# A change to a kernel

A Trainium2 kernel in raw Bass. Each change is traced through the code before it is run; then its result is given, and at the end why.

## The inputs

From the reference program:

~~~python
D_MODEL = 1024
BATCH = 1
SEQ = 128
DEPTH = 1
DEC_BATCH = 1
DEC_SEQ = 512
PAST_LEN = 128
GRID_W = 64
H_A = D_MODEL // 128
DK_A = 64
DV_A = 64
H_B = D_MODEL // 256
DQK_B = 64
DV_B = 128
A_QK = H_A * DK_A
A_V = H_A * DV_A
B_QK = H_B * 2 * DQK_B
B_V = H_B * DV_B
MIX_WIDTH = A_V + B_V
IN_SIZES = (A_QK, A_QK, A_V, A_V, 2 * H_A, 2 * H_A, B_QK, B_QK, B_V)
IN_COLS = 2 * A_QK + 2 * A_V + 4 * H_A + 2 * B_QK + B_V
CONV_K = 5
CHUNK = 64
Q_BLOCK = 128
D_FF = ((8 * D_MODEL // 3 + 127) // 128) * 128
N_MOD = 9
ROPE_THETA = 10000.0
ROPE_AXIS_DIM = DQK_B // 2
ROPE_PAIRS = ROPE_AXIS_DIM // 2
EPS = 1e-6
kernel_name = 'hybrid_deltanet_diffattn_prefix_dit_step'
~~~

The reference program's inputs, by name, type and shape:

~~~text
x_prompt: float32 [1, 128, 1024]
x_sample: float32 [1, 512, 1024]
cache_diff_k: float32 [1, 1, 128, 4, 2, 64]
cache_diff_v: float32 [1, 1, 128, 4, 128]
state_delta: float32 [1, 1, 2, 8, 64, 64]
c: float32 [1, 1024]
c_ctx: float32 [1024]
w_ada: float32 [1, 1024, 9216]
b_ada: float32 [1, 9216]
norm_ffn1: float32 [1, 1024]
w_ffn1_in: float32 [1, 1024, 5632]
w_ffn1_out: float32 [1, 2816, 1024]
norm_mix: float32 [1, 1024]
w_in: float32 [1, 1024, 3616]
conv_w: float32 [1, 5, 1536]
a_log: float32 [1, 2, 8]
dt_bias: float32 [1, 2, 8]
delta_norm: float32 [1, 64]
lambda_q1: float32 [1, 64]
lambda_k1: float32 [1, 64]
lambda_q2: float32 [1, 64]
lambda_k2: float32 [1, 64]
diff_norm: float32 [1, 128]
w_out: float32 [1, 1024, 1024]
norm_ffn2: float32 [1, 1024]
w_ffn2_in: float32 [1, 1024, 5632]
w_ffn2_out: float32 [1, 2816, 1024]
norm_final: float32 [1024]
~~~

## The kernel

This version passes the check below. Parts that the changes do not touch are left out, as marked.

~~~python
import math
from contextlib import ExitStack
import numpy as np
import concourse.bass as bass
from concourse import mybir
F32 = mybir.dt.float32
F32R = mybir.dt.float32r
ALU = mybir.AluOpType
ACT = mybir.ActivationFunctionType
AX = mybir.AxisListType
P = 128
D = 1024
KD = D // P
TC, TS = 128, 512
T = TC + TS
NT = T // P
HT = T // 2
DFF = 2816
NJ = DFF // P
HA, DK = 8, 64
HB = 4
NMOD = 9
CONV = 5
EPS = 1e-6
LAM_INIT = 0.8 - 0.6 * math.exp(-0.3 * 0)
LEVELS = [1, 2, 4, 8, 16, 32, 64]
COL_DEC = 2048
NDB = 4 * HA
COL_B = COL_DEC + NDB
# ... lines 30 to 35 stand in the diff
ROUNDS = [(2 * NT + 3 - c) // 4 for c in range(4)]
PE_C, DVE_C, POOL_C = 3, 6, 2
# ... lines 38 to 43 stand in the diff
    return x[(slice(None), bass.ds(j, 1)) + (rest or (slice(None),))].rearrange("p a b -> p (a b)")
def halves(x):
    return x.rearrange("p (a b) -> p a b", a=2)
def heads4(x, n):
    return x.rearrange("p (h n) -> p h n", n=n)
def spread(x, n):
    return x[:, :, None].broadcast_to([x.shape[0], x.shape[1], n])
N_IN, N_OUT = 2 * NJ, NJ
FFN_TILES = N_IN + N_OUT
TILE_FFN = [0, FFN_TILES + 28 + 8]
TILE_WIN = FFN_TILES
TILE_WBV = TILE_WIN + 24
TILE_WOUT = TILE_WIN + 28
PAIR = 2 * P
# ... lines 58 to 60 left out
def shape_constants():
    i = np.arange(P)
    ident = np.eye(P)
# ... lines 64 to 68 left out
    after, before = (i[:, None] < i[None, :]) * 1.0, (i[:, None] > i[None, :]) * 1.0
    level, sides = [], []
    for b in LEVELS:
        half = (i // b) % 2
# ... lines 73 to 84 left out
class Chain:
    def __init__(self, eng, sem):
        self.eng, self.sem, self.n, self.reg, self.m = eng, sem, 0, None, 0
    def link(self, ins):
        ins.then_inc(self.sem, 1)
        self.m += 1
        self.wait_back(0)
# ... lines 92 to 94 left out
    def wait_back(self, k):
        at = self.n + self.m - k
        self.eng.wait_ge(self.sem, at if self.reg is None else self.reg + at)
# ... lines 98 to 100 left out
    def done(self, iters):
        assert self.m == self.per, (self.m, self.per)
        self.n, self.m, self.reg = self.n + iters * self.per, 0, None
def hybrid_step(nc, x_prompt, x_sample, cache_diff_k, cache_diff_v, state_delta, c, c_ctx, w_ada, b_ada,
# ... lines 105 to 108 left out
    with ctx:
        def sem(name):
            return ctx.enter_context(nc.semaphore(name))
        def holder(stack):
            return lambda name, shape, dt=F32: stack.enter_context(nc.sbuf_tensor(name, shape, dt))
        sb = holder(ctx)
# ... lines 115 to 120 left out
        with ExitStack() as s:
            h_hi, h_lo = [[holder(s)(f"h_{n}0", [P, 4, T], F32R)] for n in ("hi", "lo")]
# ... lines 123 to 126 left out
        cond = sb("cond", [P, KD, 2])
        ident = sb("ident", [P, P])
        ones_d = sb("ones_d", [P, P])
        cols_a = sb("cols_a", [P, 120])
        cols_b = sb("cols_b", [P, 62])
# ... lines 132 to 137 stand in the diff
        scratch = [sb(f"scratch{i}", [P, T]) for i in range(2)]
        silu_g, act_f = square, scratch
# ... lines 140 to 146 stand in the diff
            tb = holder(s)
            act_hi = tb("act_hi", [P, NJ, T], F32R)
            act_lo = tb("act_lo", [P, NJ, T], F32R)
            ada_ffn = [tb(f"ada_ffn{i}", [P, D]) for i in range(2)]
            ada_acc = tb("ada_acc", [P, 2 * PAIR])
            ada_accs = [ada_acc] + scratch
# ... lines 153 to 161 left out
        dn_col = mb("dn_col", [P, 1])
        with ExitStack() as s:
            tb = holder(s)
# ... lines 165 to 187 left out
            att_q = q_b
        with ExitStack() as s:
            tb = holder(s)
# ... lines 191 to 206 left out
        ps = ctx.enter_context(nc.psum_tensor("ps", [P, 8, 512], F32))
# ... lines 208 to 218 left out
        w_landed = [sem(f"w_landed{i}") for i in range(2)]
        w_hi_ready, w_lo_ready, tile_done = sem("w_hi_ready"), sem("w_lo_ready"), sem("tile_done")
        small_in, x_in = sem("small_in"), sem("x_in")
        ada_landed = [sem(f"ada_landed{i}") for i in range(8)]
        ada_in = [sem(f"ada_in{i}") for i in range(2)]
        ada_read, ada_summed, mods_ready = sem("ada_read"), sem("ada_summed"), sem("mods_ready")
        ada_used, ones_set = sem("ada_used"), sem("ones_set")
        cols_turned, cols_ready, cond_ready = sem("cols_turned"), sem("cols_ready"), sem("cond_ready")
        x_turned, x_copied = sem("x_turned"), sem("x_copied")
# ... lines 228 to 233 stand in the diff
        mix_in, proj_out, conv_ready, conv_silu = sem("mix_in"), sem("proj_out"), sem("conv_ready"), sem("conv_silu")
        pads_set, gate_split, gate_mm, vb_ready = sem("pads_set"), sem("gate_split"), sem("gate_mm"), sem("vb_ready")
        sc_pe, sc_act, sc_dve = sem("scalars_pe"), sem("scalars_act"), sem("scalars_dve")
        l2_sq, l2_mm, l2_var, l2_sd, l2_done = [sem("l2_" + n) for n in ("sq", "mm", "var", "sd", "done")]
        rot_mm, rot_cos, rot_done = sem("rot_mm"), sem("rot_cos"), sem("rot_done")
# ... lines 239 to 246 stand in the diff
        c_pe, c_dve, c_pool = [[sem(f"scan_{n}{b}") for b in range(4)] for n in ("pe", "dve", "pool")]
        o_pe, o_dve, o_act = sem("delta_out_pe"), sem("delta_out_dve"), sem("delta_out_act")
        o_normed, o_scaled, o_hi, o_lo = [sem("delta_out_" + n) for n in ("normed", "scaled", "hi", "lo")]
        y_scaled, y_turned, y_copied = sem("y_scaled"), sem("y_turned"), sem("y_copied")
        block = ctx.enter_context(nc.Block())
        X_BASE = [0, 16]
        SEQ = [1, 3]
        ffn_w = [(w_ffn1_in, w_ffn1_out), (w_ffn2_in, w_ffn2_out)]
        win = w_in[0].rearrange("(k p) n -> p k n", p=P)
        @block.sync
        def _(sp):
# ... lines 258 to 262 left out
            sp.dma_start(ident[:], consts[:, 0:P]).then_inc(small_in, 16)
            for at, src in rows:
                sp.dma_start(rows_a[at:at + src.shape[0], :], src).then_inc(small_in, 16)
            sp.dma_start(rows_b[0:60, :], conv_w[0].rearrange("t (m p) -> (t m) p", p=P)).then_inc(small_in, 16)
            for k in range(2):
                sp.dma_start(rows_b[60:61, k * DK:(k + 1) * DK], delta_norm).then_inc(small_in, 16)
            sp.dma_start(rows_b[61:62, :], diff_norm).then_inc(small_in, 16)
            sp.dma_start(x_tok[:, 0, :], x_prompt[0]).then_inc(x_in, 16)
# ... lines 271 to 280 stand in the diff
                col = i * PAIR + 2 * KD * P
                src = ada_v[:, 4 * q:4 * q + 4, col:col + PAIR] if isinstance(i, int) else \
                    ada_v[:, 4 * q:4 * q + 4, bass.ds(col, PAIR)]
                sp.dma_start(ada_ffn[q][:].rearrange("p (k n) -> p k n", k=4), src).then_inc(ada_in[q], 16)
            def w_load(n, s, src, first=False):
                if not first:
                    sp.wait_ge(w_lo_ready, n - 1)
                sp.dma_start(w_raw[s][:].rearrange("p (a b) -> p a b", a=src.shape[1]), src)\
                    .then_inc(w_landed[s], 16)
            def ffn_loads(f):
# ... lines 291 to 295 left out
                if f == 0:
                    sp.wait_ge(x_copied, 2 * NT)
                    sp.wait_ge(ada_used, 2 * KD)
# ... lines 299 to 306 left out
                for hf in range(2):
# ... lines 308 to 310 left out
                    if f == 0:
                        for i in range(1, 11):
                            w_load(n + i, (n + i) % 2, wo[:, 2 * i:2 * i + 2, cols])
                            if i <= 6:
                                ada_load(NJ + 3 * hf + (i - 1) // 2, (i - 1) % 2)
                        continue
                    with sp.Fori(0, 5) as i:
# ... lines 318 to 323 stand in the diff
            sp.dma_start(gate_w[:].rearrange("p (k n) -> p k n", k=KD), win[:, :, COL_DEC:COL_DEC + NDB]).then_inc(mix_in, 16)
            sp.dma_start(vecs[:, 0, :], a_log.rearrange("a d h -> a (d h)").broadcast_to([P, 16])).then_inc(mix_in, 16)
            sp.dma_start(vecs[:, 1, :], dt_bias.rearrange("a d h -> a (d h)").broadcast_to([P, 16])).then_inc(mix_in, 16)
            for i, v in enumerate((lambda_q1, lambda_k1, lambda_q2, lambda_k2)):
# ... lines 328 to 334 stand in the diff
            for q in range(4):
                w_load(TILE_WBV + q, q % 2, win[:, 2 * q:2 * q + 2, COL_B + 1024:COL_B + 1536])
            wo = w_out[0].rearrange("(k p) n -> p k n", p=P)
            for m in range(2):
                w_load(TILE_WOUT + m, m % 2, wo[:, :, m * P:(m + 1) * P])
# ... lines 340 to 366 left out
        def _(act):
            own = Chain(act, act_own)
            def w_high(n, s, first=False):
# ... lines 370 to 372 left out
                nc.scalar.copy(w_hi[s][:], w_raw[s][:]).then_inc(w_hi_ready, 1)
            def square_of(k, seq, after):
                if after is not None:
                    act.wait_ge(x_updated, after + k + 1)
                if seq * 8 + k >= 2:
                    act.wait_ge(sq_added, seq * 8 + k - 1)
                nc.scalar.activation(square[k % 2][:], x_t[:, k, :], ACT.Square).then_inc(sq_ready, 1)
# ... lines 380 to 386 stand in the diff
                    act.wait_ge(hn_ready, nth * 8 + k + 1)
                    if k >= 2:
                        act.wait_ge(h_ready, nth * 8 + k - 1)
                    for grp, a, b in ((0, 0, TC), (1, TC, T)):
                        ins = nc.scalar.activation(square[k % 2][:, a:b], scratch[k % 2][:, a:b], ACT.Identity,
# ... lines 392 to 394 left out
            def ffn(f):
                base, J = TILE_FFN[f], NJ * f
                def hidden(j, par, first):
# ... lines 398 to 405 left out
                    nc.scalar.copy(pick(act_hi, j), act_f[par][:]).then_inc(acthi_ready, 1)
# ... lines 407 to 421 left out
            nc.scalar.copy(cols_a[:], ps[:, 0, 0:120]).then_inc(cols_ready, 1)
# ... lines 423 to 460 left out
            for m in range(12, 28):
# ... lines 462 to 489 left out
                if 14 <= m < 22:
# ... lines 491 to 495 left out
                    nc.scalar.activation(square[i % 2][:], pre[:, i, 0:T], ACT.Square).then_inc(l2_sq, 1)
                if 16 <= m < 24:
                    i = m - 16
                    act.wait_ge(l2_var, i + 1)
                    nc.scalar.activation(scratch[i % 2][:], scratch[i % 2][:], ACT.Sqrt).then_inc(l2_sd, 1)
                if m == 25:
                    act.wait_ge(kt_turned, 1)
                    nc.scalar.copy(nk_tok[:], ps[:, 6, :]).then_inc(kt_copied, 1)
                if m == 27:
                    act.wait_ge(kt_turned, 2)
                    nc.scalar.copy(k_all[:, :, 0:P], heads4(ps[:, 6, :], P)).then_inc(kt_copied, 1)
# ... lines 507 to 510 left out
            def weights_out(v):
                nk = ATT_UNITS[v][2]
                act.wait_ge(s_turn, v + 1)
                if v >= 1:
                    act.wait_ge(s_pv, v)
                if nk == P:
                    nc.scalar.copy(att_wt[:, 0:P], ps[:, 4, 0:P]).then_inc(s_turned, 1)
                else:
# ... lines 519 to 525 stand in the diff
                        act.wait_ge(s_wts, v - 1)
                    x = att_p[v % 2][m]
                    if nk == P:
                        src, dst = ps[:, 2 * m, 0:P], x[:, 0:P]
                    else:
# ... lines 531 to 549 stand in the diff
                nc.scalar.copy((k_tok, v_tok)[i % 2][:, i // 2, :], ps[:, 4 + i % 4, :]).then_inc(kv_copied, 1)
            for k, c, r, t, g in make_schedule():
                if k == 0:
# ... lines 553 to 567 left out
            for t in range(NT):
                nc.scalar.activation(sq_o[t], o_acc[:, t, :], ACT.Square).then_inc(o_act, 1)
            act.wait_ge(o_dve, 1)
            nc.scalar.activation(o_sum[:], o_sum[:], ACT.Sqrt).then_inc(o_act, 1)
            for t in range(NT):
                act.wait_ge(o_scaled, t + 1)
                nc.scalar.copy(h_hi[0][:, :, t * P:(t + 1) * P], heads4(scratch[t % 2][:, 0:512], P)).then_inc(o_hi, 1)
# ... lines 575 to 582 left out
            for i in range(2 * NT):
                act.wait_ge(y_turned, i + 1)
                nc.scalar.copy(y_tok[:, i // 2, (i % 2) * 512:(i % 2) * 512 + 512], ps[:, i % 4, :]).then_inc(y_copied, 1)
        @block.vector
        def _(dve):
            own = Chain(dve, dve_own)
            def w_low(n, s):
# ... lines 590 to 603 stand in the diff
                for k in range(KD):
                    dve.wait_ge(hf_ready, nth * 8 + k + 1)
                    hi, lo = h_hi[k // 4][:, k % 4, :], h_lo[k // 4][:, k % 4, :]
                    own.link(nc.vector.tensor_copy(hi, square[k % 2][:]))
                    nc.vector.tensor_tensor(lo, square[k % 2][:], hi.bitcast(F32), ALU.subtract).then_inc(h_ready, 1)
            def update_x(m, banks, gate):
# ... lines 610 to 613 left out
                ins.then_inc(x_updated, 1)
            def ada_part(i, q, acc):
                dve.wait_ge(ada_in[q], i * 16 + 16)
                for k in range(4):
                    w = ada_ffn[q][:, k * PAIR:(k + 1) * PAIR]
                    for g in range(2):
                        a, col = acc[:, g * PAIR:(g + 1) * PAIR], cond[:, 4 * q + k, g:g + 1]
                        if q == 0 and k == 0:
                            ins = nc.vector.tensor_scalar(a, w, col, None, ALU.mult)
                        else:
                            own.wait_back(1)
# ... lines 625 to 631 left out
            def mods_of(i, bank, n):
                m = i * 2 + 2 * KD
                at = slice(m, m + 2 * n) if isinstance(i, int) else bass.ds(m, 2 * n)
                nc.vector.tensor_tensor(mods[:, at, :], ps[:, bank, 400:400 + 4 * n].rearrange("p (m a) -> p m a", a=2),
                                        spread(cols_a[:, at], 2), ALU.add).then_inc(mods_ready, 1)
            def ffn(f):
                base, J = TILE_FFN[f], NJ * f
                def hidden(j, par, first=False):
# ... lines 640 to 650 left out
                    nc.vector.tensor_tensor(halves(act_f[par][:]), halves(silu_g[par][:]),
                                            ps[:, 4 * par + 2:4 * par + 4, 0:HT], ALU.mult).then_inc(act_ready, 1)
                    dve.wait_ge(acthi_ready, j + (J + 1))
                    nc.vector.tensor_tensor(pick(act_lo, j), act_f[par][:], pick(act_hi, j).bitcast(F32),
                                            ALU.subtract).then_inc(actlo_ready, 1)
# ... lines 656 to 668 left out
                if f == 0:
                    dve.wait_ge(mods_ready, NJ - 1)
                own.link(nc.vector.tensor_scalar(gate, gate, 0.5, None, ALU.mult))
                for hf in range(2):
                    n = base + N_IN + 11 * hf
                    if f == 0:
                        dve.wait_ge(ada_summed, NJ + 3 * hf)
# ... lines 676 to 684 left out
                        w_low(n + 11, (n + 11) % 2)
                    dve.wait_ge(tile_done, n + 11)
                    if f == 0:
# ... lines 688 to 699 stand in the diff
            dve.wait_ge(ada_used, 2 * KD)
            own.link(nc.vector.tensor_tensor(mods[:, 0:2 * KD, :], ps[:, 7, 0:4 * KD].rearrange("p (m a) -> p m a", a=2),
                                             spread(cols_a[:, 0:2 * KD], 2), ALU.add))
            modulate(0)
# ... lines 704 to 709 stand in the diff
                if not isinstance(m, int) or m >= 2:
                    dve.wait_ge(conv_silu, m - 1)
                tap = lambda t: cols_b[:, bass.ds(m + 12 * t, 1)] if not isinstance(m, int) else cols_b[:, m + 12 * t:m + 12 * t + 1]
                own.link(nc.vector.tensor_scalar(conv_acc[k][:], pick(pre, m, slice(0, T + 2)), tap(0), None, ALU.mult))
# ... lines 714 to 726 left out
            def l2_mean(i):
# ... lines 728 to 730 left out
                nc.vector.tensor_scalar(halves(scratch[i % 2][:]), ps[:, 4:6, 0:HT], EPS, None, ALU.add).then_inc(l2_var, 1)
            def l2_scale(i):
                dve.wait_ge(l2_sd, i + 1)
                own.link(nc.vector.reciprocal(scratch[i % 2][:], scratch[i % 2][:]))
                nc.vector.scalar_tensor_tensor(pre[:, i, 0:T], pre[:, i, 0:T], DK ** -0.5 if i < 4 else 1.0,
                                               scratch[i % 2][:], op0=ALU.mult, op1=ALU.mult).then_inc(l2_done, 1)
            def rotate(r):
# ... lines 738 to 741 left out
                nc.vector.tensor_tensor(dst, rot_sin[r % 2][:, 0:TS], conv_acc[r % 2][:, 0:TS], ALU.add).then_inc(rot_done, 1)
            dve.wait_ge(mix_in, 16 * 11)
            for m in range(12, 28):
# ... lines 745 to 770 left out
                if m == 16:
# ... lines 772 to 778 left out
                    nc.vector.tensor_tensor(ekg[:], total, gc[:], ALU.subtract).then_inc(sc_dve, 1)
# ... lines 780 to 785 left out
            def att_max(v, m):
                nk = ATT_UNITS[v][2]
# ... lines 788 to 792 left out
            def att_weights(v):
                nk, a = ATT_UNITS[v][2], att_s[:, v % 2, :]
                dve.wait_ge(s_exp, 2 * v + 2)
                own.link(nc.vector.reciprocal(a[:, 4:6], a[:, 2:4]))
                own.link(nc.vector.tensor_tensor(a[:, 5:6], a[:, 5:6], lam_t[:, 4:5], ALU.mult))
                own.link(nc.vector.tensor_scalar(att_v[:, 0:nk], att_p[v % 2][1][:, 0:nk], a[:, 5:6], None, ALU.mult))
                if v >= 1:
                    dve.wait_ge(s_turn, v)
                nc.vector.scalar_tensor_tensor(att_w[:, 0:nk], att_p[v % 2][0][:, 0:nk], a[:, 4:5], att_v[:, 0:nk],
                                               op0=ALU.mult, op1=ALU.subtract).then_inc(s_wts, 1)
            def att_out(v):
                hb, q0, nk = ATT_UNITS[v]
                dve.wait_ge(s_pv, v + 1)
# ... lines 806 to 830 stand in the diff
                d, g = b // 2, b % 2
                return d, g, tile_of(s, d), 8 * d + 4 * g
            for k, c, r, t, g in make_schedule():
                pe0, bank = r * PE_T, 2 * c
# ... lines 835 to 843 left out
                if k == 2:
                    dve.wait_ge(t_dve[c], r * DVE_T + 2)
                    nc.vector.tensor_tensor(x_w[c][:], x_w[c][:], t_cols[c][:], ALU.add).then_inc(t_dve[c], 1)
                if k == 5:
                    dve.wait_ge(t_pe[c], pe0 + 4)
                    dve.wait_ge(t_pool[c], r * POOL_T + 2)
                    nc.vector.tensor_tensor(m_t[c][:], heads4(ps[:, bank, :], P), tt_cols[c][:], ALU.mult).then_inc(t_dve[c], 1)
# ... lines 851 to 858 left out
                if n >= 1 and part == 1:
                    dve.wait_ge(t_pe[c], pe0 + 9 + 3 * (n - 1))
                    dve.wait_ge(t_pool[c], r * POOL_T + 4 + n)
                    nc.vector.tensor_tensor(t_all[:, t, g, :], t_all[:, t, g, :], ps[:, bank, :],
                                            ALU.subtract).then_inc(t_dve[c], 1)
# ... lines 864 to 886 left out
            def scan_c(s, b):
# ... lines 888 to 900 left out
                nc.vector.tensor_tensor(o_acc[:, t, g * 256:g * 256 + 256], o_acc[:, t, g * 256:g * 256 + 256],
                                        oq[b], ALU.add).then_inc(c_dve[b], 1)
# ... lines 903 to 910 left out
            nc.vector.tensor_scalar(o_sum[:], o_sum[:], 1.0 / DK, EPS, ALU.mult, ALU.add).then_inc(o_dve, 1)
            dve.wait_ge(o_act, NT + 1)
            own.link(nc.vector.reciprocal(o_sum[:], o_sum[:]))
            for t in range(NT):
                nc.vector.tensor_tensor(heads4(o_acc[:, t, :], DK), heads4(o_acc[:, t, :], DK),
                                        spread(o_sum[:, t, :], DK), ALU.mult).then_inc(o_normed, 1)
# ... lines 917 to 924 left out
            for t in range(NT):
# ... lines 926 to 928 left out
                nc.vector.tensor_tensor(h_lo[0][:, :, t * P:(t + 1) * P], heads4(scratch[t % 2][:, 0:512], P),
                                        h_hi[0][:, :, t * P:(t + 1) * P].bitcast(F32), ALU.subtract).then_inc(o_lo, 1)
            for m in range(8):
# ... lines 932 to 937 stand in the diff
            norm(3)
            dve.wait_ge(rstd_ready, 4)
            for k in range(KD):
                nc.vector.scalar_tensor_tensor(x_t[:, k, :], x_t[:, k, :], cols_a[:, 112 + k:113 + k], rstd[:],
                                               op0=ALU.mult, op1=ALU.mult).then_inc(y_scaled, 1)
# ... lines 943 to 967 stand in the diff
                nc.gpsimd.memset(pre[:, :, a:a + 2], 0.0).then_inc(pads_set, 1)
            nc.gpsimd.memset(ones_1[:], 1.0).then_inc(pads_set, 1)
            pool.wait_ge(mix_in, 16 * 11)
            pool.wait_ge(conv_silu, 12)
            for r in range(8):
                pool.wait_ge(proj_out, 17 + r)
                src = q_b[:, r % 4, TC:T] if r < 4 else k_b[:, r % 4, TC:T]
# ... lines 975 to 981 stand in the diff
            pool.wait_ge(kv_copied, 2 * NT)
            nc.gpsimd.memset(o_acc, 0.0).then_inc(st_clear, 1)
            for k, c, r, t, g in make_schedule():
                tt, dve0, pool0 = heads4(t_all[:, t, g, :], P), r * DVE_T, r * POOL_T
                if k == 2:
                    pool.wait_ge(t_act[c], r * ACT_T + 2)
                    nc.gpsimd.tensor_tensor(tt_cols[c][:], tt_cols[c][:], m_t[c][:], ALU.add).then_inc(t_pool[c], 1)
# ... lines 989 to 995 left out
                if k == 7:
                    pool.wait_ge(t_pool[c], pool0 + 3)
                    nc.gpsimd.tensor_tensor(tt, over4(const("ident")), tt, ALU.subtract).then_inc(t_pool[c], 1)
# ... lines 999 to 1007 left out
            for s in range(NT):
                for b in range(4):
# ... lines 1010 to 1012 left out
                        pool.wait_ge(c_pe[b], s * PE_C)
                    nc.gpsimd.tensor_tensor(t_one[b][:], heads4(t_all[:, t, g, :], P), tri, ALU.mult).then_inc(c_pool[b], 1)
# ... lines 1015 to 1023 stand in the diff
                hi, lo = weights
                xh, xl = x_parts
                nc.tensor.matmul(out, lo, xh, start=start, stop=False)
                nc.tensor.matmul(out, hi, xl, start=False, stop=False)
                return nc.tensor.matmul(out, hi, xh, start=False, stop=stop)
            def dense(s, banks, per_k=None):
                for k in range(KD):
# ... lines 1031 to 1033 left out
                    for half in range(2):
                        x = [h[k // 4][:, k % 4, half * HT:half * HT + HT] for h in (h_hi, h_lo)]
                        ins = product(ps[:, banks + half, 0:HT], k, w, x, k == 0, k == KD - 1)
# ... lines 1037 to 1046 stand in the diff
                ins.then_inc(ada_used, 1)
            def ada_sum(i, bank, at, acc):
                pe.wait_ge(ada_read, i * 2 + 2)
                for u in range(2):
                    for g in range(2):
                        c = 400 + 4 * at + 2 * u + g
                        ins = nc.tensor.matmul(ps[:, bank, c:c + 1], acc[:, g * PAIR + u * P:g * PAIR + (u + 1) * P],
                                               ones_col[:], start=True, stop=True)
                ins.then_inc(ada_summed, 1)
            def ffn(f):
# ... lines 1057 to 1068 left out
                def down(n, s, j, mm_wait, start, stop):
                    pe.wait_ge(w_lo_ready, n + 1)
                    for jj in range(2):
                        for mm in range(4):
                            if mm_wait is not None and jj == 0:
                                pe.wait_ge(x_updated, mm_wait + mm + 1)
                            at = jj * 512 + mm * P
# ... lines 1076 to 1085 left out
                pe.wait_ge(actlo_ready, NJ * (f + 1))
                for hf in range(2):
# ... lines 1088 to 1090 left out
                    elif f == 0:
                        pe.wait_ge(x_updated, X_BASE[f] + 1)
                        for i in range(3):
                            ada_sum(NJ + i, 0, i, ada_accs[i])
                    down(n, n % 2, 0, X_BASE[f] if hf else None, True, False)
                    with pe.Fori(0, 4) as i:
                        for k in range(2):
# ... lines 1098 to 1107 stand in the diff
            pe.wait_ge(x_in, 32)
            for i in range(2 * NT):
                t, q = i // 2, i % 2
                if i >= 4:
                    pe.wait_ge(x_copied, i - 3)
                for a in range(4):
                    ins = nc.tensor.transpose(ps[:, 2 + i % 4, a * P:(a + 1) * P], x_tok[:, t, (4 * q + a) * P:(4 * q + a + 1) * P],
                                              ident[:])
# ... lines 1116 to 1127 stand in the diff
            dense(1, 2).then_inc(tile_done, 1)
            with pe.Fori(0, 5) as i:
                for k in range(2):
                    pe.wait_ge(w_lo_ready, i * 2 + (TILE_WIN + 3 + k))
# ... lines 1132 to 1204 left out
            def scores(v):
                hb, q0, nk = ATT_UNITS[v]
# ... lines 1207 to 1218 left out
            def turn(v):
                nk = ATT_UNITS[v][2]
                pe.wait_ge(s_wts, v + 1)
                if v >= 1:
                    pe.wait_ge(s_turned, v)
                for kt in range(nk // P):
                    ins = nc.tensor.transpose(ps[:, 4 + kt // 4, (kt % 4) * P:(kt % 4 + 1) * P], att_w[:, kt * P:(kt + 1) * P],
                                              ident[:])
                ins.then_inc(s_turn, 1)
            def weigh(v):
                hb, q0, nk = ATT_UNITS[v]
                pe.wait_ge(s_turned, v + 1)
                if v >= 1:
                    pe.wait_ge(s_out, v)
                for kt in range(nk // P):
                    vals = cv_tok[:, hb * P:(hb + 1) * P] if nk > P and kt == 0 else v_b[:, kt, hb * P:(hb + 1) * P]
                    ins = nc.tensor.matmul(ps[:, 6, 0:P], vals, att_wt[:, kt * P:(kt + 1) * P],
                                           start=(kt == 0), stop=(kt == nk // P - 1))
                ins.then_inc(s_pv, 1)
            pe.wait_ge(kt_copied, 2)
# ... lines 1239 to 1268 stand in the diff
            def products(t, g, c, bank, which, e):
                for h in (e, e + 2):
                    ins = nc.tensor.matmul(ps[:, bank, h * P:(h + 1) * P], qk(t, g, h, 4), qk(t, g, h, which),
# ... lines 1272 to 1277 left out
            for k, c, r, t, g in make_schedule():
                dve0, pool0, bank = r * DVE_T, r * POOL_T, 2 * c
                if k == 0:
# ... lines 1281 to 1284 left out
                    for d in range(2):
                        for h in range(4):
                            col = g_t[:, t, 8 * d + 4 * g + h:8 * d + 4 * g + h + 1]
# ... lines 1288 to 1364 left out
            with pe.Fori(0, 3) as i:
                for k in range(2):
                    pe.wait_ge(w_lo_ready, i * 2 + (TILE_WOUT + 3 + k))
# ... lines 1368 to 1379 stand in the diff
                for a in range(4):
                    ins = nc.tensor.transpose(ps[:, i % 4, a * P:(a + 1) * P], x_t[:, 4 * q + a, t * P:(t + 1) * P], ident[:])
                ins.then_inc(y_turned, 1)
# ... lines 1383 to 1386 left out
_OUTS = [(1, TC, D), (1, TS, D), (TC, HB * P), (TC, HB * P), (2, HA, DK, DK)]
def kernel(**inputs):
# ... lines 1389 to 1401 left out
    y_p, y_s, nk, nv, ns = (r.results[0][f"out_{i}"] for i in range(len(_OUTS)))
    return (y_p, y_s, nk.reshape(1, 1, TC, HB, 2, DK), nv.reshape(1, 1, TC, HB, P),
            ns.reshape(1, 1, 2, HA, DK, DK))
~~~

## The check

Each version is built for the chip and then run in the instruction-level simulator with its race detector on. The run must end, and the outputs must be finite and agree with the reference within bounds. A version can fail by a data race, a semaphore race, a deadlock, NaN or inf, wrong values, a read of memory that it has not written, or a refusal by the build. The simulator fills memory that was never written with NaN and refuses most reads of bytes that still belong to an earlier tile.

## Change 1, to the kernel above

~~~diff
--- before.py
+++ after.py
@@ -30,6 +30,7 @@
 SEGS = [(0, 0, 0, 0, TC), (1, 0, TC, TC, HT - TC), (1, 1, 0, HT, HT)]
 ATT_UNITS = [(hb, 0, TC) for hb in range(HB)] + [(hb, q, P + TS) for hb in range(HB) for q in range(TC, T, P)]
 NU = len(ATT_UNITS)
+NORM_END = NU + 5
 PE_T, DVE_T, ACT_T, POOL_T = 24, 23, 3, 10
 MAKE_ORDER = [0, 1, 4, 2, 3]
 MAKE_STAGES, MAKE_LAG = 26, 7
@@ -38,6 +39,10 @@
 ADA_MARKS = 14
 def tile_of(step, d):
     return step if d == 0 else (0 if step == 0 else NT - step)
+def norm_at(v):
+    return divmod(v - 5, 4) if v >= 5 else (None, None)
+def heads4_of(x, j):
+    return x[:, :, 0:TC] if j == 0 else heads4(x[:, j - 1, TC:T], P)
 def pick(x, j, *rest):
     if isinstance(j, int):
         return x[(slice(None), j) + rest]
@@ -132,6 +137,7 @@
         mods = sb("mods", [P, NMOD * KD, 2])
         scales = sb("scales", [P, 3, KD, 2])
         root_dummy = sb("root_dummy", [P, 1])
+        tok_rs = sb("tok_rs", [P, 8])
         rstd = sb("rstd", [P, T])
         sumsq = sb("sumsq", [P, T])
         square = [sb(f"square{i}", [P, T]) for i in range(2)]
@@ -140,7 +146,7 @@
         with ExitStack() as s:
             tb = holder(s)
             x_tok = tb("x_tok", [P, NT, D])
-            ada_ring = [tb(f"ada_ring{i}", [P, D]) for i in range(8)]
+            ada_ring = [tb(f"ada_ring{i}", [P, D]) for i in range(2 * KD)]
             rows_a = tb("rows_a", [120, P])
             rows_b = tb("rows_b", [62, P])
         with ExitStack() as s:
@@ -228,6 +234,7 @@
         dve_own, act_own, pool_own = sem("dve_own"), sem("act_own"), sem("pool_own")
         sq_ready, sq_added, x_updated = sem("sq_ready"), sem("sq_added"), sem("x_updated")
         mean_mm, var_ready, sd_ready = sem("mean_mm"), sem("var_ready"), sem("sd_ready")
+        tokrs_ready, spread_mm = sem("tokrs_ready"), sem("spread_mm")
         scales_ready, rstd_ready, hn_ready, hf_ready, h_ready = sem("scales_ready"), sem("rstd_ready"), sem("hn_ready"), sem("hf_ready"), sem("h_ready")
         silu_ready, act_ready, acthi_ready, actlo_ready = (sem("silu_ready"), sem("act_ready"),
                                                            sem("acthi_ready"), sem("actlo_ready"))
@@ -239,8 +246,8 @@
         kt_turned, kt_copied = sem("kt_turned"), sem("kt_copied")
         s_mm, s_max, s_exp, s_wts, s_turn, s_turned, s_pv, s_out = [
             sem("att_" + n) for n in ("scores", "max", "exp", "weights", "turn", "turned", "pv", "out")]
-        an_sq, an_mm, an_var, an_sd, an_tmp, an_hi, an_done = [
-            sem("att_norm_" + n) for n in ("sq", "mm", "var", "sd", "tmp", "hi", "done")]
+        an_sq, an_mm, an_var, an_sd, an_rs, an_spread, an_tmp, an_hi, an_done = [
+            sem("att_norm_" + n) for n in ("sq", "mm", "var", "sd", "rs", "spread", "tmp", "hi", "done")]
         kv_out, st_out, st_in, st_clear, y_out = sem("kv_out"), sem("st_out"), sem("st_in"), sem("st_clear"), sem("y_out")
         kv_turned, kv_copied = sem("kv_turned"), sem("kv_copied")
         t_pe, t_dve, t_act, t_pool = [[sem(f"make_t_{n}{c}") for c in range(4)] for n in ("pe", "dve", "act", "pool")]
@@ -271,10 +278,8 @@
             sp.dma_start(x_tok[:, 1:NT, :], x_sample[0].rearrange("(t p) d -> p t d", p=P)).then_inc(x_in, 16)
             ada_v = w_ada[0].rearrange("(k p) n -> p k n", p=P)
             for n in range(2 * KD):
-                if n >= 8:
-                    sp.wait_ge(ada_used, n - 7)
-                sp.dma_start(ada_ring[n % 8][:].rearrange("p (k n) -> p k n", k=KD),
-                             ada_v[:, :, n * P:(n + 1) * P]).then_inc(ada_landed[n % 8], 16)
+                sp.dma_start(ada_ring[n][:].rearrange("p (k n) -> p k n", k=KD),
+                             ada_v[:, :, n * P:(n + 1) * P]).then_inc(ada_landed[n // 2], 16)
             def ada_load(i, q, first=False):
                 if not first:
                     sp.wait_ge(ada_read, i * 2 + (q - 1))
@@ -318,6 +323,8 @@
                         for k in range(2):
                             w_load(i * 2 + (n + 1 + k), (n + 1 + k) % 2, wo[:, bass.ds(i * 4 + (2 + 2 * k), 2), cols])
             ffn_loads(0)
+            for k in range(2):
+                w_load(TILE_WIN + k, k, win[:, :, k * P:(k + 1) * P])
             sp.wait_ge(tile_done, FFN_TILES)
             sp.dma_start(cst[:], consts).then_inc(mix_in, 16)
             sp.dma_start(rope_sb[:], rope).then_inc(mix_in, 16)
@@ -328,7 +335,7 @@
                 sp.dma_start(lam_in[:, i, :], v.broadcast_to([P, DK])).then_inc(mix_in, 16)
             sp.dma_start(ck_tok[:], cache_diff_k[0, 0].rearrange("t h m d -> t (h m d)")).then_inc(mix_in, 16)
             sp.dma_start(cv_tok[:], cache_diff_v[0, 0].rearrange("t h e -> t (h e)")).then_inc(mix_in, 16)
-            for i0, iters, col in ((0, 8, 0), (16, 4, COL_B)):
+            for i0, iters, col in ((2, 7, 2 * P), (16, 4, COL_B)):
                 with sp.Fori(0, iters) as i:
                     for k in range(2):
                         w_load(i * 2 + (TILE_WIN + i0 + k), k, win[:, :, bass.ds(i * (2 * P) + (col + k * P), P)])
@@ -380,7 +387,9 @@
             def norm(seq):
                 nc.scalar.activation(root_dummy[:], ident[:, 0:1], ACT.Sqrt)
                 act.wait_ge(var_ready, seq + 1)
-                nc.scalar.activation(rstd[:], rstd[:], ACT.Sqrt).then_inc(sd_ready, 1)
+                nc.scalar.activation(tok_rs[:, 0:NT], tok_rs[:, 0:NT], ACT.Sqrt).then_inc(sd_ready, 1)
+                act.wait_ge(spread_mm, seq + 1)
+                nc.scalar.copy(halves(rstd[:]), ps[:, 2:4, 0:HT]).then_inc(rstd_ready, 1)
             def modulate(nth):
                 act.wait_ge(scales_ready, nth + 1)
                 for k in range(KD):
@@ -519,7 +528,8 @@
                     nc.scalar.copy(att_wt[:, 0:512], ps[:, 4, :])
                     nc.scalar.copy(att_wt[:, 512:T], ps[:, 5, 0:P]).then_inc(s_turned, 1)
             act.wait_ge(rot_done, 8)
-            for v, (hb, q0, nk) in enumerate(ATT_UNITS):
+            def exponentials(v):
+                nk = ATT_UNITS[v][2]
                 for m in range(2):
                     act.wait_ge(s_max, 2 * v + m + 1)
                     if m == 0 and v >= 2:
@@ -531,19 +541,22 @@
                         src, dst = ps[:, 2 * m:2 * m + 2, 0:HT], halves(x[:, 0:T])
                     nc.scalar.activation(dst, src, ACT.Exp, bias=att_s[:, v % 2, m:m + 1], scale=DK ** -0.5,
                                          accum_out=att_s[:, v % 2, 2 + m:3 + m]).then_inc(s_exp, 1)
-                if v >= 1:
+            for v in range(NORM_END):
+                if v < NU:
+                    exponentials(v)
+                if 1 <= v <= NU:
                     weights_out(v - 1)
-            weights_out(NU - 1)
-            act.wait_ge(s_out, NU)
-            for hb in range(HB):
-                if hb >= 1:
-                    act.wait_ge(an_mm, hb)
-                nc.scalar.activation(square[0][:], att_q[:, hb, :], ACT.Square).then_inc(an_sq, 1)
-                act.wait_ge(an_var, hb + 1)
-                nc.scalar.activation(rstd[:], rstd[:], ACT.Sqrt).then_inc(an_sd, 1)
-                act.wait_ge(an_tmp, hb + 1)
-                nc.scalar.copy(h_hi[1][:, hb, :], scratch[0][:]).then_inc(an_hi, 1)
-            act.wait_ge(an_done, 4)
+                j, k = norm_at(v)
+                if k == 0:
+                    act.wait_ge(s_out, 4 * j + 4)
+                    nc.scalar.activation(heads4(square[0][:, 0:512], P), heads4_of(att_q, j), ACT.Square).then_inc(an_sq, 1)
+                if k == 1:
+                    act.wait_ge(an_var, j + 1)
+                    nc.scalar.activation(tok_rs[:, 0:4], tok_rs[:, 0:4], ACT.Sqrt).then_inc(an_sd, 1)
+                if k == 3:
+                    act.wait_ge(an_tmp, j + 1)
+                    nc.scalar.copy(heads4_of(h_hi[1], j), heads4(scratch[0][:, 0:512], P)).then_inc(an_hi, 1)
+            act.wait_ge(an_done, 5)
             act.wait_ge(kv_out, 32)
             for i in range(2 * NT):
                 act.wait_ge(kv_turned, i + 1)
@@ -590,14 +603,23 @@
                 dve.wait_ge(w_hi_ready, n + 1)
                 nc.vector.tensor_tensor(w_lo[s][:], w_raw[s][:], w_hi[s][:].bitcast(F32), ALU.subtract)\
                     .then_inc(w_lo_ready, 1)
+            def add_square(k, seq):
+                dve.wait_ge(sq_ready, seq * 8 + k + 1)
+                if k == 0:
+                    if seq >= 1:
+                        dve.wait_ge(mean_mm, seq)
+                    nc.vector.tensor_copy(sumsq[:], square[0][:]).then_inc(sq_added, 1)
+                else:
+                    dve.wait_ge(sq_added, seq * 8 + k)
+                    nc.vector.tensor_tensor(sumsq[:], sumsq[:], square[k % 2][:], ALU.add).then_inc(sq_added, 1)
             def norm(seq):
                 dve.wait_ge(mean_mm, seq + 1)
-                nc.vector.tensor_scalar(halves(rstd[:]), ps[:, 0:2, 0:HT], EPS, None, ALU.add).then_inc(var_ready, 1)
+                nc.vector.tensor_scalar(tok_rs[:, 0:NT], ps[:, 0, 0:NT], EPS, None, ALU.add).then_inc(var_ready, 1)
                 dve.wait_ge(sd_ready, seq + 1)
-                nc.vector.reciprocal(rstd[:], rstd[:]).then_inc(rstd_ready, 1)
+                nc.vector.reciprocal(tok_rs[:, 0:NT], tok_rs[:, 0:NT]).then_inc(tokrs_ready, 1)
             def modulate(nth):
-                if nth == 1:
-                    dve.wait_ge(mods_ready, NJ + 2)
+                if nth >= 1:
+                    dve.wait_ge(mods_ready, NJ + nth)
                 nc.vector.scalar_tensor_tensor(scales[:, nth], mods[:, 24 * nth + 8:24 * nth + 16, :], 1.0,
                                                spread(cols_a[:, 88 + 8 * nth:96 + 8 * nth], 2),
                                                op0=ALU.add, op1=ALU.mult).then_inc(scales_ready, 1)
@@ -688,12 +710,13 @@
                         mods_of((NJ - 1, NJ)[hf], 0, (1, 3)[hf])
                     for mm in range(4):
                         update_x(4 * hf + mm, 2 * mm, 2 + 6 * f)
-                if f == 0:
-                    dve.wait_ge(ada_summed, NJ + 6)
-                    mods_of(NJ + 3, 7, 3)
+                        if mm >= 1:
+                            add_square(4 * hf + mm - 1, SEQ[f])
+                    add_square(4 * hf + 3, SEQ[f])
             nc.vector.memset(ones_col[:], 1.0)
             nc.vector.memset(ones_d[:], 1.0 / D).then_inc(ones_set, 1)
-            dve.wait_ge(x_copied, 2 * NT)
+            for k in range(KD):
+                add_square(k, 0)
             norm(0)
             w_low(0, 0)
             dve.wait_ge(cols_ready, 2)
@@ -704,6 +727,8 @@
             ffn(0)
             norm(1)
             modulate(1)
+            dve.wait_ge(ada_summed, NJ + 6)
+            mods_of(NJ + 3, 7, 3)
             def conv(m, k):
                 w_low(m + (TILE_WIN + 1), 1 - k)
                 dve.wait_ge(proj_out, m + 1)
@@ -806,25 +831,30 @@
                 nc.vector.tensor_copy(att_q[:, hb, q0:q0 + P], ps[:, 6, 0:P]).then_inc(s_out, 1)
             att_max(0, 0)
             att_max(0, 1)
-            for v in range(NU):
+            for v in range(NORM_END):
+                j, k = norm_at(v)
+                if k == 2:
+                    dve.wait_ge(an_sd, j + 1)
+                    nc.vector.reciprocal(tok_rs[:, 0:4], tok_rs[:, 0:4]).then_inc(an_rs, 1)
                 if v + 1 < NU:
                     att_max(v + 1, 0)
-                att_weights(v)
+                if v < NU:
+                    att_weights(v)
                 if v + 1 < NU:
                     att_max(v + 1, 1)
-                if v >= 1:
+                if 1 <= v <= NU:
                     att_out(v - 1)
-            att_out(NU - 1)
-            for hb in range(HB):
-                dve.wait_ge(an_mm, hb + 1)
-                nc.vector.tensor_scalar(halves(rstd[:]), ps[:, 0:2, 0:HT], D / P, EPS, ALU.mult, ALU.add).then_inc(an_var, 1)
-                dve.wait_ge(an_sd, hb + 1)
-                own.link(nc.vector.reciprocal(rstd[:], rstd[:]))
-                nc.vector.scalar_tensor_tensor(scratch[0][:], att_q[:, hb, :], dn_col[:], rstd[:],
-                                               op0=ALU.mult, op1=ALU.mult).then_inc(an_tmp, 1)
-                dve.wait_ge(an_hi, hb + 1)
-                nc.vector.tensor_tensor(h_lo[1][:, hb, :], scratch[0][:], h_hi[1][:, hb, :].bitcast(F32),
-                                        ALU.subtract).then_inc(an_done, 1)
+                if k == 1:
+                    dve.wait_ge(an_mm, j + 1)
+                    nc.vector.tensor_scalar(tok_rs[:, 0:4], ps[:, 7, 0:4], D / P, EPS, ALU.mult, ALU.add).then_inc(an_var, 1)
+                if k == 2:
+                    dve.wait_ge(an_spread, j + 1)
+                    nc.vector.scalar_tensor_tensor(heads4(scratch[0][:, 0:512], P), heads4_of(att_q, j), dn_col[:],
+                                                   heads4(ps[:, 7, :], P), op0=ALU.mult, op1=ALU.mult).then_inc(an_tmp, 1)
+                if k == 3:
+                    dve.wait_ge(an_hi, j + 1)
+                    nc.vector.tensor_tensor(heads4_of(h_lo[1], j), heads4(scratch[0][:, 0:512], P),
+                                            heads4_of(h_hi[1], j).bitcast(F32), ALU.subtract).then_inc(an_done, 1)
             dve.wait_ge(sc_act, 8)
             dve.wait_ge(st_clear, 3)
             def where(s, b):
@@ -932,6 +962,7 @@
                 w_low(TILE_WOUT + m + 1, (m + 1) % 2)
                 dve.wait_ge(tile_done, TILE_WOUT + m + 1)
                 update_x(m, 2 * (m % 2), 5)
+                add_square(m, 2)
             norm(2)
             modulate(2)
             ffn(1)
@@ -943,25 +974,15 @@
         @block.gpsimd
         def _(pool):
             own = Chain(pool, pool_own)
-            def add_squares(seq):
-                for k in range(KD):
-                    pool.wait_ge(sq_ready, seq * 8 + k + 1)
-                    if k == 0:
-                        if seq >= 1:
-                            pool.wait_ge(mean_mm, seq)
-                        nc.gpsimd.tensor_copy(sumsq[:], square[0][:]).then_inc(sq_added, 1)
-                    else:
-                        pool.wait_ge(sq_added, seq * 8 + k)
-                        nc.gpsimd.tensor_tensor(sumsq[:], sumsq[:], square[k % 2][:], ALU.add).then_inc(sq_added, 1)
             def scale_x(nth, seq):
                 pool.wait_ge(rstd_ready, seq + 1)
+                if seq == 1:
+                    pool.wait_ge(ada_summed, NJ + 6)
                 for k in range(KD):
                     if k >= 2:
                         pool.wait_ge(hf_ready, nth * 8 + k - 1)
                     nc.gpsimd.tensor_tensor(scratch[k % 2][:], x_t[:, k, :], rstd[:], ALU.mult).then_inc(hn_ready, 1)
-            add_squares(0)
             scale_x(0, 0)
-            add_squares(1)
             scale_x(1, 1)
             pool.wait_ge(tile_done, FFN_TILES)
             for a in (0, TC + 2, T + 4):
@@ -975,7 +996,7 @@
                 if r >= 2:
                     pool.wait_ge(rot_done, r - 1)
                 nc.gpsimd.tensor_tensor(conv_acc[r % 2][:, 0:TS], src, rope_sb[:, 0:TS], ALU.mult).then_inc(rot_cos, 1)
-            pool.wait_ge(an_done, 4)
+            pool.wait_ge(an_done, 5)
             pool.wait_ge(kv_out, 32)
             nc.gpsimd.memset(st[0][:], 0.0).then_inc(st_clear, 1)
             nc.gpsimd.memset(st[1][:], 0.0).then_inc(st_clear, 1)
@@ -1015,9 +1036,7 @@
                     nc.gpsimd.tensor_tensor(heads4(kg[b], DK), heads4(k_tok[:, t, g * 256:g * 256 + 256], DK),
                                             spread(ekg[:, t, 8 * d + 4 * g:8 * d + 4 * g + 4], DK), ALU.mult)\
                         .then_inc(c_pool[b], 1)
-            add_squares(2)
             scale_x(2, 2)
-            add_squares(3)
         @block.tensor
         def _(pe):
             def product(out, k0, weights, x_parts, start, stop):
@@ -1037,10 +1056,18 @@
                 return ins
             def mean(seq):
                 pe.wait_ge(sq_added, 8 * (seq + 1))
-                for half in range(2):
-                    ins = nc.tensor.matmul(ps[:, half, 0:HT], ones_d[:], sumsq[:, half * HT:half * HT + HT],
-                                           start=True, stop=True)
+                for t in range(NT):
+                    ins = nc.tensor.matmul(ps[:, 0, t:t + 1], sumsq[:, t * P:(t + 1) * P], ones_d[:, 0:1], start=True, stop=True)
                 ins.then_inc(mean_mm, 1)
+            def spread_rs(seq):
+                pe.wait_ge(tokrs_ready, seq + 1)
+                for t in range(NT):
+                    for a, b in ((t * P, min(t * P + P, HT)), (max(t * P, HT), t * P + P)):
+                        if a < b:
+                            bank, at = 2 + a // HT, a % HT
+                            ins = nc.tensor.matmul(ps[:, bank, at:at + b - a], tok_rs[:, t:t + 1].broadcast_to([P, P]),
+                                                   ident[:, a - t * P:b - t * P], start=True, stop=True)
+                ins.then_inc(spread_mm, 1)
             def ada(tile, out):
                 for a in range(KD):
                     ins = nc.tensor.matmul(out, tile[:, a * P:(a + 1) * P], cond[:, a, :], start=(a == 0), stop=(a == KD - 1))
@@ -1098,10 +1125,6 @@
                             down(i * 2 + (n + 1 + k), (n + 1 + k) % 2, i * 4 + (2 + 2 * k), None, False, False)
                     down(n + 9, (n + 9) % 2, 18, None, False, False)
                     down(n + 10, (n + 10) % 2, 20, None, False, True)
-                if f == 0:
-                    pe.wait_ge(x_updated, X_BASE[f] + 8)
-                    for i in range(3):
-                        ada_sum(NJ + 3 + i, 7, i, ada_accs[i])
             pe.wait_ge(small_in, 16 * 12)
             nc.tensor.transpose(ps[:, 0, 0:120], rows_a[:], ident[0:120, 0:120]).then_inc(cols_turned, 1)
             nc.tensor.transpose(ps[:, 1, 0:62], rows_b[:], ident[0:62, 0:62]).then_inc(cols_turned, 1)
@@ -1116,12 +1139,20 @@
                 ins.then_inc(x_turned, 1)
             pe.wait_ge(cond_ready, 2)
             pe.wait_ge(ones_set, 1)
-            mean(0)
             for n in range(2 * KD):
-                pe.wait_ge(ada_landed[n % 8], 16 * (n // 8 + 1))
-                ada(ada_ring[n % 8], ps[:, 7, 2 * n:2 * n + 2])
+                if n == 6:
+                    mean(0)
+                if n == 10:
+                    spread_rs(0)
+                if n % 2 == 0:
+                    pe.wait_ge(ada_landed[n // 2], 32)
+                ada(ada_ring[n], ps[:, 7, 2 * n:2 * n + 2])
             ffn(0)
             mean(1)
+            pe.wait_ge(x_updated, X_BASE[0] + 8)
+            for i in range(3):
+                ada_sum(NJ + 3 + i, 7, i, ada_accs[i])
+            spread_rs(1)
             pe.wait_ge(w_lo_ready, TILE_WIN + 1)
             dense(0, 0, 8).then_inc(tile_done, 1)
             pe.wait_ge(w_lo_ready, TILE_WIN + 2)
@@ -1239,30 +1270,39 @@
             pe.wait_ge(rot_done, 8)
             pe.wait_ge(vb_ready, 1)
             scores(0)
-            for v in range(NU):
+            for v in range(NORM_END):
+                j, k = norm_at(v)
+                if k == 2:
+                    pe.wait_ge(an_rs, j + 1)
+                    for i in range(4):
+                        ins = nc.tensor.matmul(ps[:, 7, i * P:(i + 1) * P], tok_rs[:, i:i + 1].broadcast_to([P, P]), ident[:],
+                                               start=True, stop=True)
+                    ins.then_inc(an_spread, 1)
                 if v + 1 < NU:
                     scores(v + 1)
-                turn(v)
-                if v >= 1:
+                if v < NU:
+                    turn(v)
+                if 1 <= v <= NU:
                     weigh(v - 1)
-            weigh(NU - 1)
-            for hb in range(HB):
-                pe.wait_ge(an_sq, hb + 1)
-                if hb >= 1:
-                    pe.wait_ge(an_var, hb)
-                for half in range(2):
-                    ins = nc.tensor.matmul(ps[:, half, 0:HT], ones_d[:], square[0][:, half * HT:half * HT + HT],
-                                           start=True, stop=True)
-                ins.then_inc(an_mm, 1)
+                if k == 0:
+                    pe.wait_ge(an_sq, j + 1)
+                    if j >= 1:
+                        pe.wait_ge(an_tmp, j)
+                    for i in range(4):
+                        ins = nc.tensor.matmul(ps[:, 7, i:i + 1], square[0][:, i * P:(i + 1) * P], ones_d[:, 0:1],
+                                               start=True, stop=True)
+                    ins.then_inc(an_mm, 1)
             pe.wait_ge(l2_done, 8)
             for i in range(2 * NT):
+                if i == 3:
+                    pe.wait_ge(an_tmp, 5)
                 if i >= 4:
                     pe.wait_ge(kv_copied, i - 3)
                 for a in range(4):
                     ins = nc.tensor.transpose(ps[:, 4 + i % 4, a * P:(a + 1) * P],
                                               pre[:, 4 + 4 * (i % 2) + a, (i // 2) * P:(i // 2 + 1) * P], ident[:])
                 ins.then_inc(kv_turned, 1)
-            pe.wait_ge(an_done, 4)
+            pe.wait_ge(an_done, 5)
             def qk(t, g, h, which):
                 rows = slice((h % 2) * DK, (h % 2) * DK + DK)
                 return pre[rows, which + 2 * g + h // 2, t * P:(t + 1) * P]
@@ -1368,12 +1408,14 @@
                     pe.wait_ge(x_updated, i * 2 + (8 + 1 + k))
                     dense(k, 2 * k).then_inc(tile_done, 1)
             mean(2)
+            spread_rs(2)
             ffn(1)
             mean(3)
+            spread_rs(3)
             for i in range(2 * NT):
                 t, q = i // 2, i % 2
                 if i == 0:
-                    pe.wait_ge(var_ready, 4)
+                    pe.wait_ge(rstd_ready, 4)
                     pe.wait_ge(y_scaled, KD)
                 if i >= 4:
                     pe.wait_ge(y_copied, i - 3)
~~~

### Trace

1. Hunks in order.
- Adds `NORM_END`, `norm_at`, `heads4_of`, `tok_rs` [P,8], a 16-tile `ada_ring`, and semaphores `tokrs_ready`, `spread_mm`, `an_rs`, `an_spread`.
- SP: all 16 ada loads go out without a wait, two per `ada_landed`. Tiles 66 and 67 load before `tile_done` 66. The mixer loop becomes 7 trips from tile 68.
- ACT: `norm` takes the root of `tok_rs` and copies banks 2-3 to `rstd`. The attention norm is threaded into the unit loop.
- DVE: `add_square` replaces the Pool adds, the norm is per token, and the last `mods_of` moves after `modulate(1)`.
- Pool: loses its adds and gains a wait on `ada_summed`. `an_done` targets become 5.
- PE: `mean` has one column per token tile, `spread_rs` is new, `ada_sum` moves, and the attention norm uses bank 7.

2. Space. x_tok takes 20480 bytes, the ring 16*4096 = 65536 and the rows 1024, so 87040. The sibling act_hi plus act_lo take 112640, before ada_ffn. The first stack stays below ada_ffn, so the early `ada_ffn` loads miss the ring. Does the ring now lie under act_lo (from byte 56320)? Yes. DVE runs `dve.wait_ge(ada_used, 2 * KD)` before `modulate(0)` and writes act_lo only later, so the PE reads are finished. The row transposes sit earlier still in PE order.

3. `ada_landed[n // 2]` receives 16+16, and the only wait is for 32. The Trainium skill's DMA page warns about a partial count on a shared semaphore; 32 is the full sum, so neither DMA can be outstanding. n=0, 8, 14 use semaphores 0, 4, 7, and the odd n follows in PE order.

4. Weights. `w_load(66)` waits `w_lo_ready` 65, so tile 64 has left slot 0. `w_load(67)` waits 66, so tile 65 has left slot 1. The loop covers 68..81 at columns 256 + 256i + 128k, the last 1920. All 16 tiles appear once with the right slots.

5. Mean arithmetic. lhsT is `sumsq[:, tP:(t+1)P]` and rhs is `ones_d[:, 0:1]`, giving a token on each partition in column t of bank 0. Each column has its own start and stop. Clearing bits leaves the other columns' data, as the PSUM page states.

6. Spread arithmetic. The stationary operand is tok_rs column t repeated, the moving one identity columns, so out[m,n] = tok_rs[n]. t=0: bank 2, 0..128. t=2: (256,320) in bank 2, and (320,384) in bank 3 at 0 with ident 64..128. t=4: bank 3, 192..320. The 640 columns are covered once. The repeat is a free-dim step of 0, with partitions still from dim 0.

7. Banks around `norm`. Spread 0 overwrites banks 2-3, where x was transposed. It follows `tokrs_ready`, `mean_mm` and `sq_added` 8, which follow squares of every x block. The ACT body before that is left out, but its squares need x_t. For seq 2, the last w_out tile in banks 2-3 is read by `update_x(7)` before `add_square(7, 2)`. For seq 3, the y transposes wait `rstd_ready` 4, which covers both the bank 0 read and the ACT copy. Dense writes follow h_ready, which descends from rstd_ready.

8. `add_square`. k=0 waits `mean_mm` seq before overwriting sumsq; k=1..7 wait `sq_added` 8*seq+k, which closes the same-engine read-after-write. ACT reuses square[0] at k=2 only at sq_added 8*seq+1. Could DVE block on `sq_ready` while ACT needs a later w_low? In ffn, DVE performs `w_low(n + 11)` before the updates, so ACT may even go through tile n+12 before its squares. Where ACT places its squares is in lines left out. That is unseen.

9. Moved mods. After both halves the count is (NJ-1)+2 = NJ+1, which is `modulate(1)`'s new target. `mods_of(NJ)` fills 60..65 and the late one 66..71. `modulate(1)` needs 24..39 and the mix gate 40..47; ffn 2's gate needs 64..71 and follows `modulate(2)`'s wait for NJ+2. Does Pool overwrite scratch while `ada_sum` reads it as an accumulator? `pool.wait_ge(ada_summed, NJ + 6)` precedes `scale_x(1, 1)`'s writes. PE performs these sums before `spread_rs(1)` and neither needs Pool, so no cycle. Bank 7 was last read by `update_x`, covered by `x_updated` 8.

10. Attention mapping. NU=20. v=5 gives (0,0), v=12 gives (1,3), v=24 gives (4,3). Group 0 is units 0..3, the four prompt heads; group j is head j-1 and its four query tiles. ACT waits s_out 4j+4, which DVE reaches at v=4j+4, one trip earlier. For j=4, s_out 20 arrives at v=20 and the square at v=21. `heads4_of` gives [P,4,128] both ways. D/P times 1/D is 1/128.

11. Attention hazards.
- square[0]: the next write follows ACT's wait on an_var, itself after an_mm.
- tok_rs: var, root, reciprocal and spread are chained by an_var, an_sd, an_rs; the next var write follows DVE's an_spread wait.
- Bank 7: spread follows the var read; the next mean waits `an_tmp` j.
- scratch[0]: the next an_tmp write follows an_hi. DVE's low read follows an_hi, which follows an_tmp.
- One PSUM input in the scalar_tensor_tensor, fp32: legal.

12. Deadlock, v=7. PE first waits an_rs 1. DVE at the top of v=7 waits an_sd 1 from ACT's v=6, which waits an_var 1 from DVE's v=6 end, which waits an_mm 1 from PE's v=5 end, which waits an_sq 1 from ACT's v=5. DVE's v=6 also needs scores(7), issued in PE's v=6. No arrow points forward. At v=23 the unit parts are skipped and the same order holds.

13. After attention. kv transposes use banks 4..7. Bank 4/5 reads precede weigh(19); bank 6's last read precedes s_out 20, hence an_sq 5, which PE waited for; bank 7 has `pe.wait_ge(an_tmp, 5)` at i=3. Five groups make an_done 5, matching ACT, PE and Pool.

14. Earlier writes. h_hi[1] and h_lo[1], square[0] and scratch[0] are now written while attention runs. Whether any attention tensor shares those bytes stands in lines left out. No printed line shows sharing: att_q is q_b, and att_p, att_v, att_w, att_wt have their own names.

15. Weighing. No printed line gives a fault. The riskiest new access is the bank 7 reuse between groups, closed by `pe.wait_ge(an_tmp, j)` and the wait at i=3. What remains is the unseen ACT square order and hidden aliasing. The forecast is a pass.

Verdict before the run: it passes the check (chance of passing: 79 in 100).

### Result

The version passed the check.

## Why change 1 passed

A near version failed with a data race:

~~~text
PsumBankConflict: PSUM bank conflict (core 0): DVE READ(ps) and the earlier PE WRITE(ps) both use PSUM bank 7, partitions 0-31, and nothing orders them: the earlier instruction is PE instruction #5195 and engine DVE is only synchronized with PE instructions through #5179.
Prior Instruction I-7707 :  PE Matmult out=[dt.float32@ps_set+3968:[[4096, 128], [1, 128]]] in=[dt.float32@ident_set:[[128, 128], [1, 128]], dt.float32@pre_set+7234:[[7752, 128], [1, 128]]] start_tensor_calc=True stop_tensor_calc=True is_transpose=True tile_size=(128, 128) tile_position=(0, 0)  update:S[kv_turned]++1
[cut]
~~~

From that version to this one:

~~~diff
--- before.py
+++ after.py
@@ -1295,4 +1295,6 @@
             pe.wait_ge(l2_done, 8)
             for i in range(2 * NT):
+                if i == 3:
+                    pe.wait_ge(an_tmp, 5)
                 if i >= 4:
                     pe.wait_ge(kv_copied, i - 3)
~~~

The change moves the token-norm work of attention into bank 7. Group 4's spread matmuls write `ps[:, 7, i * P:(i + 1) * P]` at v=23, and DVE reads `heads4(ps[:, 7, :], P)` as an operand of the multiply that raises `an_tmp` to 5. PE then starts the kv transposes, which write `ps[:, 4 + i % 4, ...]`, so trip i=3 is the first to enter bank 7. `pe.wait_ge(an_tmp, 5)` at i=3 holds it until DVE has finished reading.

The near version lacks only that wait. Its message names a PE transpose at ps offset 3968 = 7*512 + 384, reading `pre` at 7234 = 11*646 + 128. That is i=3, a=3, and its update is `kv_turned`. The DVE read is not printed in full; it is likely group 4's multiply. Four trips of four transposes end at #5195, so the last instruction before them is #5179, exactly where the message puts DVE's knowledge of PE, as `an_spread` 5 would give. `l2_done` and `kv_copied` order nothing here.

The deciding rule comes from the message and the PSUM page: two engines on one bank and quadrant must be ordered. Between groups, `pe.wait_ge(an_tmp, j)` does the same work.

The trace in hindsight. The forecast was right. Step 13 decided it, naming `pe.wait_ge(an_tmp, 5)` at i=3 as the guard of bank 7; step 15 ranks that reuse as the riskiest access. Step 7 on ACT's work before the first norm, step 8 on where ACT issues its squares and how far it may run ahead, and step 14 on aliasing rested on left-out lines. The pass settles, for the simulator, that the square order does not deadlock and that no race on shared bytes was reported. The chip was not run.

To carry over. When a side computation is threaded into a loop and takes a PSUM bank of its own, find the first later phase that cycles through that bank, and check that its first write there is ordered after the last read, not only after the last write.
